# A change to a kernel

A Trainium2 kernel in Tile for eight cores. Each change is traced through the code before it is run; then its result is given, and at the end why.

## The inputs

From the reference program:

~~~python
D_MODEL = 1024
BATCH = 1
SEQ = 256
DEPTH = 1
HEAD_DIM = 64
N_Q_HEADS = D_MODEL // HEAD_DIM
N_KV_HEADS = N_Q_HEADS // 4
Q_PER_KV = N_Q_HEADS // N_KV_HEADS
ATTN_WIDTH = N_Q_HEADS * HEAD_DIM
KV_WIDTH = N_KV_HEADS * HEAD_DIM
WINDOW = 128
ATTN_BLOCK = 128
ROPE_THETA = 10000.0
CONV_WIDTH = D_MODEL
CONV_KERNEL = 3
N_BRANCH = 2
IN_WIDTH = ATTN_WIDTH + 2 * KV_WIDTH + 3 * CONV_WIDTH + N_BRANCH * D_MODEL
N_EXPERTS = 32
TOP_K = 4
D_FF = D_MODEL
SWIGLU_LIMIT = 7.0
SWIGLU_ALPHA = 1.702
MOE_BLOCK = 128
RMS_EPS = 1e-5
kernel_name = "hybrid_swa_shortconv_moe_block"
_drawn_inputs = setup_float32
def setup_float32(seed: int = 0) -> dict:
    key = jax.random.key(0)
    ks = jax.random.split(key, 20)
    f32 = jnp.float32
    nrm = lambda k, shape, s: jax.random.normal(k, shape, f32) * s
    L = DEPTH
    return {
        "x": nrm(ks[0], (BATCH, SEQ, D_MODEL), 1.0),
        "g_mix": 1.0 + nrm(ks[1], (L, D_MODEL), 0.02),
        "w_in": nrm(ks[2], (L, D_MODEL, IN_WIDTH), D_MODEL ** -0.5),
        "b_in": nrm(ks[3], (L, IN_WIDTH), 0.02),
        "sinks": nrm(ks[4], (L, N_Q_HEADS), 0.5),
        "w_conv": nrm(ks[5], (L, CONV_KERNEL, CONV_WIDTH), CONV_KERNEL ** -0.5),
        "w_attn_o": nrm(ks[6], (L, ATTN_WIDTH, D_MODEL), ATTN_WIDTH ** -0.5),
        "w_conv_o": nrm(ks[7], (L, CONV_WIDTH, D_MODEL), CONV_WIDTH ** -0.5),
        "w_out": nrm(ks[8], (L, D_MODEL, D_MODEL), D_MODEL ** -0.5),
        "g_ffn": 1.0 + nrm(ks[9], (L, D_MODEL), 0.02),
        "w_router": nrm(ks[10], (L, D_MODEL, N_EXPERTS), D_MODEL ** -0.5),
        "b_router": nrm(ks[11], (L, N_EXPERTS), 0.01),
        "w_gate": nrm(ks[12], (L, N_EXPERTS, D_MODEL, D_FF), D_MODEL ** -0.5),
        "b_gate": nrm(ks[13], (L, N_EXPERTS, D_FF), 0.02),
        "w_up": nrm(ks[14], (L, N_EXPERTS, D_MODEL, D_FF), D_MODEL ** -0.5),
        "b_up": nrm(ks[15], (L, N_EXPERTS, D_FF), 0.02),
        "w_down": nrm(ks[16], (L, N_EXPERTS, D_FF, D_MODEL), D_FF ** -0.5),
        "b_down": nrm(ks[17], (L, N_EXPERTS, D_MODEL), 0.02),
        "g_final": 1.0 + nrm(ks[18], (D_MODEL,), 0.02),
    }
def setup_float32(seed=0):
    import zlib
    import numpy as np
    out = dict(_drawn_inputs(seed))
    spreads = {}
    factors = {'sinks': 4.911, 'b_gate': 6.776, 'b_up': 8.0, 'b_down': 6.53, 'g_final': 2.902}
    for name, (base, spread) in spreads.items():
        noise = np.random.default_rng([zlib.crc32(name.encode()), seed]).standard_normal(out[name].shape)
        drawn = base * np.exp(spread * noise) if base else spread * noise
        out[name] = __import__('jax').numpy.asarray(drawn.astype(out[name].dtype))
    for name, factor in factors.items():
        out[name] = (out[name] * factor).astype(out[name].dtype)
    return out
def setup_inputs():
    return {k: jnp.asarray(v).astype(jnp.bfloat16) for k, v in setup_float32(0).items()}
~~~

## The kernel

This version passes the check below. Parts that the changes do not touch are left out, as marked.

~~~python
import math
import ml_dtypes
import numpy as np
from concourse import bass, mybir
from concourse.replica_groups import get_hbm_peer
ALL = ("core_a", "core_b", "hbm")
SWAP = ("hbm", "core_a", "core_b")
GROUPS = [list(range(8))]
BF = mybir.dt.bfloat16
F32 = mybir.dt.float32
OP = mybir.AluOpType
ACT = mybir.ActivationFunctionType
AX = mybir.AxisListType
CAP = 64
MORE = 256 - CAP
NWARM = 13
NCH = 4
CW = 1024 // NCH
def input_shard_spec():
    return {
        "sinks": (None, ALL),
        "w_conv": (None, None, ALL),
# ... lines 23 to 26 left out
        "w_gate": (None, ALL, None, None),
        "b_gate": (None, ALL, None),
        "w_up": (None, ALL, None, None),
        "b_up": (None, ALL, None),
        "w_down": (None, ALL, None, None),
        "b_down": (None, ALL, None),
    }
def rope_tables():
    inv = 10000.0 ** (-np.arange(32, dtype=np.float32) / 32)
    ang = np.arange(256, dtype=np.float32)[None, :] * inv[:, None].astype(np.float32)
    return np.concatenate([np.cos(ang), np.sin(ang)], axis=1).astype(ml_dtypes.bfloat16)
def kernel(tc, ins, outs):
# ... lines 39 to 49 left out
    ):
        n_ps = [0]
        def psum(shape, dt=F32):
            n_ps[0] += 1
            return pp.tile(shape, dt, name=f"ps{n_ps[0]}", tag="ps")
        half_s = (pid_s % 2) * 4
        pair_s = pid_s // 2
        def slot(name, shape, dt, tag):
            return wp.tile(shape, dt, name=name, tag=tag)
# ... lines 59 to 64 left out
        x = ap.tile([128, 2, 512], BF, name="x", tag="x4")
# ... lines 66 to 68 left out
        mrk = cp.tile([1, 2], F32, name="mrk")
        def wseg(off, dst, n=256):
            nc.sync.dma_start(out=dst, in_=w_in[:, bass.ds(half_s, 4), bass.ds(off, n)])
            return dst
# ... lines 73 to 79 left out
        tab32 = cp.tile([32, 512], BF, name="tab32")
# ... lines 81 to 83 left out
        wcb = wseg(pair_s * 256 + 1536, s1[:, 1])
        wga = wseg(pair_s * 256 + 4608, s2[:, 0])
        wgc = wseg(pair_s * 256 + 5632, s2[:, 1])
        wou = wp.tile([128, 8, 128], BF, name="wou")
        nc.sync.dma_start(out=wou[:], in_=ins["w_out"][0].rearrange("(p o) f -> p o f", p=128))
        snk = cp.tile([1, 2], BF, name="snk")
        nc.sync.dma_start(out=snk[:], in_=ins["sinks"][0].unsqueeze(0))
        wc3 = cp.tile([3, 128], BF, name="wc3")
        nc.sync.dma_start(out=wc3[:], in_=ins["w_conv"][0])
        one = cp.tile([128, 128], F32, name="one")
        nc.vector.memset(one[:], 1.0)
        mhalf = cp.tile([128, 2], F32, name="mhalf")
        nc.vector.memset(mhalf[:], -0.5)
        onesb = cp.tile([128, 256], BF, name="onesb")
        nc.vector.memset(onesb[:], 1.0)
        zero = cp.tile([128, 128], F32, name="zero")
        nc.vector.memset(zero[:], 0.0)
        warm = cp.tile([128, 512], BF, name="warm")
        nc.vector.memset(warm[:], 0.0)
        atl = cp.tile([128, 2], F32, name="atl")
        nc.scalar.activation(atl[:], mhalf[:], ACT.Exp)
        ident = cp.tile([128, 128], BF, name="ident")
        nc.gpsimd.affine_select(ident[:], one[:], pattern=[[-1, 128]], compare_op=OP.is_equal, fill=0.0, base=0, channel_multiplier=1)
        mask = cp.tile([128, 2, 128], BF, name="mask")
        nc.gpsimd.affine_select(mask[:, 0, :], zero[:], pattern=[[1, 128]], compare_op=OP.is_ge, fill=-1e9, base=-1, channel_multiplier=-1)
        nc.gpsimd.affine_select(mask[:, 1, :], zero[:], pattern=[[-1, 128]], compare_op=OP.is_ge, fill=-1e9, base=0, channel_multiplier=1)
        ltri = cp.tile([128, 128], BF, name="ltri")
        nc.gpsimd.affine_select(ltri[:], one[:], pattern=[[1, 128]], compare_op=OP.is_ge, fill=0.0, base=-1, channel_multiplier=-1)
        iot = cp.tile([128, CAP], F32, name="iot")
        nc.gpsimd.iota(iot[:], pattern=[[1, CAP]], base=0, channel_multiplier=0, allow_small_or_imprecise_dtypes=True)
        i32c = cp.tile([128, 32], F32, name="i32c")
        last_iota = nc.gpsimd.iota(i32c[:], pattern=[[1, 32]], base=0, channel_multiplier=0, allow_small_or_imprecise_dtypes=True)
        for st in ("e0", "e1", "e2", "c", "o"):
            tc.hold_ready_signals(GROUPS, last_iota.ins, stream=st)
        def keep_warm(n, after=()):
            pw_ = psum([128, 512])
            for _ in range(n):
                w_ = nc.tensor.matmul(pw_[:], warm[:, 0:128], warm[:], start=True, stop=True)
                for i in after:
                    tc.add_manual_dep(w_.ins, i.ins.name, sync, reason="keep warm")
        keep_warm(NWARM)
        snd = slot("snd", [128, 7, 256], BF, "w_up33")
        rcv = slot("rcv", [128, 7, 256], BF, "w_up32")
        def send(name, dst, src):
            with tc.collective(replica_groups=GROUPS, shared_outs=[dst], sems=1, stream=name) as cc:
                for arm in tc.SwitchCoreId([mybir.EngineType.Pool], n=128):
                    p = get_hbm_peer(arm.pa)
                    cc.remote_dma(dst, src, remote_sem=cc.sems[0], pid=p.peer_pid, routing_id=p.peer_routing_id, dma_engine_mask=p.peer_dma_mask)
                cc.wait_inc(cc.sems[0], bin(p.peer_dma_mask).count("1"), acquire=[dst])
        ss1 = ap.tile([128, 2], F32, name="ss1")
        junk = slot("junk", [128, 512], BF, "w_gate22")
        junkv = slot("junkv", [128, 512], BF, "w_gate23")
        nc.vector.scalar_tensor_tensor(junk[:], x[:, 0, :], 1.0, x[:, 0, :], OP.mult, OP.mult, accum_out=ss1[:, 0:1])
        nc.vector.scalar_tensor_tensor(junkv[:], x[:, 1, :], 1.0, x[:, 1, :], OP.mult, OP.mult, accum_out=ss1[:, 1:2])
        pid_g = nc.gpsimd.partition_id()
        brow = cp.tile([6, 128], BF, name="brow")
        bkv = cp.tile([1, 2, 64], BF, name="bkv")
        with tc.issue_after(last_iota.ins):
            nc.gpsimd.dma_start(out=brow[0:1, :], in_=b_in[:, bass.ds(pid_g * 128, 128)])
            nc.gpsimd.dma_start(
                out=brow[1:6, :],
                in_=b_in[:, 1536:].rearrange("a (s f) -> (a s) f", f=1024)[:, bass.ds(pid_g * 128, 128)],
            )
            nc.gpsimd.dma_start(
                out=bkv[:], in_=b_in[:, 1024:1536].rearrange("a (j f) -> a j f", j=2)[:, :, bass.ds((pid_g // 2) * 64, 64)]
            )
        ssp = ap.tile([128, 2], F32, name="ssp")
        send("e0", ssp[:], ss1[:])
        ms1 = ap.tile([128, 2], F32, name="ms1")
        rs1 = ap.tile([128, 2], F32, name="rs1")
        nc.vector.tensor_tensor(ms1[:], ssp[:], ss1[:], OP.add)
        nc.vector.tensor_scalar(ms1[:], ms1[:], 1.0 / 1024.0, 1e-5, OP.mult, OP.add)
        pw1 = nc.gpsimd.tensor_tensor(rs1[:], ms1[:], mhalf[:], OP.pow)
        half_v = (pid_v % 2) * 4
        psgt = psum([128, 8])
        for o in range(8):
            nc.tensor.matmul(psgt[:, o : o + 1], gr[0:1, o * 128 : (o + 1) * 128], onesb[0:1, 0:1], start=True, stop=True)
        gTf = cp.tile([128, 4], F32, name="gTf")
        nc.vector.tensor_copy(gTf[:], psgt[:, bass.ds(half_v, 4)])
        hT = slot("hT", [128, 4, 256], BF, "w_up31")
        xT = psum([128, 2, 4, 128], BF)
        for t in range(2):
            for o in range(4):
                nc.tensor.transpose(xT[:, t, o, :], x[:, t, o * 128 : (o + 1) * 128], ident[:])
        nc.vector.tensor_tensor(hT[:, :, 0:128], xT[:, 0], gTf[:].unsqueeze(2).to_broadcast([128, 4, 128]), OP.mult)
        for o in range(4):
            nc.scalar.activation(hT[:, o, 128:256], xT[:, 1, o], ACT.Copy, scale=gTf[:, o : o + 1])
        stream = []
        small = []
        nosync = mybir.DependencyInfo(mybir.DependencyClass.NoSync, mybir.DependencyReason.DATA)
        def bulk(t, src, after=(), split_last=False):
            n = src.shape[1] // 2
            parts = [slice(0, n), slice(n, 2 * n)]
            if split_last:
                cuts = [0, 2, 4, 5, 6, 8]
                parts = [slice(a, b) for a, b in zip(cuts, cuts[1:])]
            for part in parts:
                d = nc.sync.dma_start(out=t[:, part], in_=src[:, part])
                if part.start % n:
                    continue
                for w in after:
                    tc.add_manual_dep(d.ins, w.ins.name, nosync, reason="slot order")
                if len(stream) >= 4:
                    tc.add_manual_dep(d.ins, stream[-4].ins.name, sync, reason="pace")
                stream.append(d)
                if len(stream) % 2 and len(stream) > 4 and small:
                    dst, src2 = small.pop(0)
                    nc.sync.dma_start(out=dst, in_=src2)
        wg, wu, wd = {}, {}, {}
        def load_gate_up(e, nm, dst, after=()):
            src = ins[nm][0, e].rearrange("(p o) f -> p o f", p=128)
            for h in range(4):
                t = slot(f"{nm}{e}{h}", [128, 2, 1024], BF, f"{nm}{e}{h}")
                bulk(t, src[:, 2 * h : 2 * h + 2, :], after)
                dst[e, h] = t
        def load_down(c):
            for e in range(4):
                t = slot(f"w_down{e}{c}", [128, 8, CW], BF, f"{('w_gate', 'w_up')[c % 2]}{c // 2}{e}")
                src = ins["w_down"][0, e].rearrange("(f p) d -> p f d", p=128)[:, :, c * CW : (c + 1) * CW]
                bulk(t, src, split_last=(c == NCH - 1 and e == 3))
                wd[e, c] = t
        gfw = cp.tile([1, 1024], BF, name="gfw")
        gfo = cp.tile([1, 128], BF, name="gfo")
        wr = cp.tile([128, 32], BF, name="wr")
        brt = cp.tile([16, 32], BF, name="brt")
        bgr = cp.tile([32, 2, 128], BF, name="bgr")
        bdn = cp.tile([4, 1024], BF, name="bdn")
        gfr = cp.tile([1, 1024], BF, name="gfr")
        small += [
            (gfw[:], ins["g_ffn"][:]),
            (gfo[:], ins["g_ffn"][:, bass.ds((pid_s % 2) * 512 + pair_s * 128, 128)]),
            (wr[:], ins["w_router"][0]),
            (brt[:], ins["b_router"][0].partition_broadcast(16)),
            (bgr[:, 0, :], ins["b_gate"][0].rearrange("e (f m) -> (e f) m", m=128)),
            (bgr[:, 1, :], ins["b_up"][0].rearrange("e (f m) -> (e f) m", m=128)),
            (bdn[:], ins["b_down"][0]),
            (gfr[:], ins["g_final"][:].unsqueeze(0)),
        ]
        for e in range(2):
            load_gate_up(e, "w_gate", wg)
            load_gate_up(e, "w_up", wu)
        def exchange(name, every, mine, **pat):
            with tc.collective(replica_groups=GROUPS, shared_outs=[every], sems=1, stream=name) as cc:
                (recv,) = cc.sems
                inc = cc.remote_dma_broadcast_einops(every, mine, remote_sem=recv, **pat)
                cc.wait_inc(recv, inc, acquire=[every])
        pid_t = nc.tensor.partition_id()
        own_t = (pid_t % 2) * 128
        peer_t = 128 - own_t
        nc.vector.tensor_copy(s3[:, :, 0:64], wk0)
        selkk = cp.tile([64, 128], BF, name="selkk")
        for j in range(2):
            nc.vector.tensor_copy(selkk[:, 64 * j : 64 * j + 64], ident[0:64, 0:64])
        def peer_part(w, dyn=True):
            ps = psum([128, 256])
            for o in range(4):
                nc.tensor.matmul(ps[:], w[:, o, bass.ds(peer_t, 128)] if dyn else w[:, o, :], hT[:, o, :], start=(o == 0), stop=(o == 3))
            return ps
        hS = slot("hS", [128, 4, 256], BF, "w_gate20")
        def send_part(k, ps):
            if k in (2, 4):
                nc.vector.tensor_copy(snd[:, k, :], ps[:])
            else:
                nc.scalar.activation(snd[:, k, :], ps[:], ACT.Copy)
        send_part(0, peer_part(wq))
        send_part(1, peer_part(s3[:, :, 64:192], dyn=False))
        send("e1", rcv[:, 0:2], snd[:, 0:2])
        for k, w in enumerate((wcc, wcx, wcb)):
            send_part(2 + k, peer_part(w))
        dg = slot("dg", [128, 2, 128], F32, "w_gate22")
        psr = psum([128, 2, 128])
        for t in range(2):
            nc.vector.tensor_scalar(dg[:, t, :], ident[:], rs1[:, t : t + 1], None, OP.mult)
            nc.tensor.matmul(psr[:, t, :], one[:], dg[:, t, :], start=True, stop=True)
        rsb = slot("rsb", [128, 256], F32, "w_up23")
        nc.scalar.activation(rsb[:], psr[:].rearrange("p t k -> p (t k)"), ACT.Copy)
        for k, w in enumerate((wga, wgc)):
            send_part(5 + k, peer_part(w))
        sel4 = cp.tile([32, 4, 32], BF, name="sel4")
        nc.vector.tensor_copy(sel4[:], ident[0:32, 0:32].unsqueeze(1).to_broadcast([32, 4, 32]))
        pst0 = psum([128, 512])
        nc.tensor.matmul(pst0[:], sel4[:].rearrange("p a b -> p (a b)"), tab32[:], start=True, stop=True)
        tab = cp.tile([128, 512], BF, name="tab")
        nc.scalar.activation(tab[:], pst0[:], ACT.Copy)
        cos, sin = tab[:, 0:256], tab[:, 256:512]
        send("e2", rcv[:, 2:7], snd[:, 2:7])
        for o in range(4):
            nc.vector.scalar_tensor_tensor(
                hS[:, o, :].rearrange("p (t k) -> p t k", t=2), xT[:, :, o], gTf[:, o : o + 1], rsb[:].rearrange("p (t k) -> p t k", t=2), OP.mult, OP.mult
            )
        nc.vector.tensor_tensor(rcv[:, 0:2], rcv[:, 0:2], rsb[:].unsqueeze(1).to_broadcast([128, 2, 256]), OP.mult)
        for k in range(2, 7):
            nc.gpsimd.tensor_tensor(rcv[:, k, :], rcv[:, k, :], rsb[:], OP.mult)
        mark = nc.gpsimd.memset(mrk[:], 0.0)
        tc.keep_in_program_order(mark)
        for st in ("mg", "lg", "x2", "pk", "rn"):
            tc.hold_ready_signals(GROUPS, mark.ins, stream=st)
        psb0 = psum([128, 8], BF)
        nc.tensor.transpose(psb0[:, 0:6], brow[:], ident[0:6, 0:6])
        psb1 = psum([128, 1])
        for j in range(2):
            nc.tensor.matmul(psb1[64 * j : 64 * j + 64, :], bkv[0:1, 0, :], onesb[0:1, 0:1], start=True, stop=True)
        bc = cp.tile([128, 7], F32, name="bc")
        nc.vector.tensor_copy(bc[:, 0:1], psb0[:, 0:1])
        nc.vector.tensor_copy(bc[:, 2:7], psb0[:, 1:6])
        nc.vector.tensor_copy(bc[:, 1:2], psb1[:])
        bch = cp.tile([128, 2], F32, name="bch")
        nc.vector.tensor_scalar(bch[:], bc[:, 5:7], 0.5, None, OP.mult)
        def proj(w, k):
            ps = psum([128, 256])
            for o in range(4):
                nc.tensor.matmul(ps[:], w[:, o, bass.ds(own_t, 128)], hS[:, o, :], start=(o == 0), stop=False)
            nc.tensor.matmul(ps[:], ident[:], rcv[:, k, :], start=False, stop=True)
            return ps
        def proj_k():
            ps = psum([128, 256])
            for o in range(4):
                nc.tensor.matmul(ps[:], s3[:, o, 0:128], hS[:, o, :], start=(o == 0), stop=False)
            nc.tensor.matmul(ps[:], selkk[:], rcv[0:64, 1, :], start=False, stop=True)
            return ps
        rot = cp.tile([128, 2, 2, 32], BF, name="rot")
        idv = ident[:].rearrange("p (h j d) -> p h j d", h=2, j=2)
        nc.vector.tensor_scalar(rot[:, :, 0, :], idv[:, :, 1, :], -1.0, None, OP.mult)
        nc.vector.tensor_copy(rot[:, :, 1, :], idv[:, :, 0, :])
        rot = rot[:].rearrange("p h j d -> p (h j d)")
        qk = []
        qkp = slot("qkp", [128, 4, 256], BF, "w_gate21")
        rpp = slot("rpp", [128, 4, 256], F32, "w_gate22")
        for j in range(2):
            ps = proj_k() if j else proj(wq, 0)
            raw, r = qkp[:, 2 * j], qkp[:, 2 * j + 1]
            a, b = rpp[:, 2 * j], rpp[:, 2 * j + 1]
            nc.scalar.activation(raw, ps[:], ACT.Identity, bias=bc[:, j : j + 1])
            pr = psum([128, 256])
            nc.tensor.matmul(pr[:], rot, raw, start=True, stop=True)
            nc.vector.scalar_tensor_tensor(a, ps[:], bc[:, j : j + 1], cos, OP.add, OP.mult)
            nc.vector.tensor_tensor(b, pr[:], sin, OP.mult)
            nc.vector.tensor_tensor(r, a, b, OP.add)
            qk.append(r)
        qT, kT = qk
        v = ap.tile([128, 2, 64], BF, name="v")
        psv = psum([128, 2, 64])
        for t in range(2):
            tt = slice(t * 128, (t + 1) * 128)
            for o in range(4):
                nc.tensor.matmul(psv[:, t, :], hS[:, o, tt], s3[:, o, 128:192], start=(o == 0), stop=False)
            nc.tensor.matmul(psv[:, t, :], rcv[64:128, 1, tt], ident[64:128, 64:128], start=False, stop=False)
            nc.tensor.matmul(psv[:, t, :], onesb[0:1, 0:128], bkv[0:1, 1, :], start=False, stop=True)
        nc.scalar.activation(v[:], psv[:], ACT.Copy)
        pw = psum([128, 4], BF)
        nc.tensor.transpose(pw[:, 0:3], wc3[:], ident[0:3, 0:3])
        wcv = cp.tile([128, 3], F32, name="wcv")
        nc.vector.tensor_copy(wcv[:], pw[:, 0:3])
        sk = cp.tile([128, 2], F32, name="sk")
        psk = psum([128, 2])
        nc.tensor.matmul(psk[:], onesb[0:1, 0:128], snk[:], start=True, stop=True)
        nc.vector.tensor_copy(sk[:], psk[:])
        cvp = slot("cvp", [128, 4, 256], F32, "w_up21")
        cc_sb = cvp[:, 0]
        psc = proj(wcc, 2)
        nc.scalar.activation(cc_sb, psc[:], ACT.Identity, bias=bc[:, 3:4])
        sc = []
        mx = ap.tile([128, 2, 2], F32, name="mx")
        for h in range(2):
            s = psum([128, 3, 128])
            pb = slice(64 * h, 64 * h + 64)
            nc.tensor.matmul(s[:, 0, :], ident[:], mask[:, 1, :], start=True, stop=False)
            nc.tensor.matmul(s[:, 0, :], qT[pb, 0:128], kT[pb, 0:128], start=False, stop=True)
            nc.tensor.matmul(s[:, 1:3, :], ident[:], mask[:], start=True, stop=False)
            nc.tensor.matmul(s[:, 1:3, :], qT[pb, 128:256], kT[pb, :], start=False, stop=True)
            nc.vector.tensor_reduce(mx[:, h, 0:1], s[:, 0, :], axis=AX.X, op=OP.max)
            nc.vector.tensor_reduce(mx[:, h, 1:2], s[:, 1:3, :], axis=AX.XY, op=OP.max)
            sc.append(s)
        m = ap.tile([128, 2, 2], F32, name="m")
        skb = sk[:].unsqueeze(2).to_broadcast([128, 2, 2])
        nc.vector.scalar_tensor_tensor(m[:], mx[:], 0.125, skb, OP.mult, OP.max)
        nm_ = ap.tile([128, 2, 2], F32, name="nm")
        nc.vector.tensor_scalar(nm_[:], m[:], -1.0, None, OP.mult)
        esd = ap.tile([128, 2, 2], F32, name="esd")
        nc.vector.tensor_tensor(esd[:], skb, m[:], OP.subtract)
        den = ap.tile([128, 2, 2], F32, name="den")
        pr_ = slot("probs", [128, 2, 3, 128], BF, "w_gate23")
        for h in range(2):
            nc.scalar.activation(pr_[:, h, 0, :], sc[h][:, 0, :], ACT.Exp, bias=nm_[:, h, 0:1], scale=0.125, accum_out=den[:, h, 0:1])
            nc.scalar.activation(pr_[:, h, 1:3, :], sc[h][:, 1:3, :], ACT.Exp, bias=nm_[:, h, 1:2], scale=0.125, accum_out=den[:, h, 1:2])
        es = ap.tile([128, 2, 2], F32, name="es")
        nc.scalar.activation(es[:], esd[:], ACT.Exp)
        dn2 = ap.tile([128, 2, 2], F32, name="dn2")
        nc.vector.tensor_tensor(dn2[:], den[:], es[:], OP.add)
        rd = ap.tile([128, 2, 2], F32, name="rd")
        nc.vector.reciprocal(rd[:], dn2[:])
        psx = proj(wcx, 3)
        u = slot("u", [128, 258], F32, "w_up22")
        nc.gpsimd.memset(u[:, 0:2], 0.0)
        nc.vector.scalar_tensor_tensor(u[:, 2:258], psx[:], bc[:, 4:5], cc_sb, OP.add, OP.mult)
        y1 = cvp[:, 1]
        nc.vector.tensor_scalar(y1, u[:, 0:256], wcv[:, 0:1], None, OP.mult)
        y2 = cvp[:, 2]
        nc.vector.scalar_tensor_tensor(y2, u[:, 1:257], wcv[:, 1:2], y1, OP.mult, OP.add)
        y3 = cvp[:, 3]
        nc.vector.scalar_tensor_tensor(y3, u[:, 2:258], wcv[:, 2:3], y2, OP.mult, OP.add)
        psb = proj(wcb, 4)
        oc = ap.tile([128, 2, 256], BF, name="oc")
        oc_w = [nc.vector.scalar_tensor_tensor(oc[:, 1, :], psb[:], bc[:, 2:3], y3, OP.add, OP.mult)]
        co_all = ap.tile([128, 2, 8, 256], BF, name="co_all", tag="big8")
        c_all, o_all = co_all[:, 0], co_all[:, 1]
        exchange("c", c_all, oc[:, 1, :], repeat="R (a o) t -> S (R a) o t", sizes={"o": 8})
        pT = slot("pT", [128, 2, 3, 128], BF, "w_up20")
        po = psum([128, 256])
        for h in range(2):
            nc.vector.tensor_scalar(pr_[:, h, 0, :], pr_[:, h, 0, :], rd[:, h, 0:1], None, OP.mult)
            nc.vector.tensor_scalar(pr_[:, h, 1:3, :], pr_[:, h, 1:3, :], rd[:, h, 1:2], None, OP.mult)
            pt = psum([128, 3, 128], BF)
            for j in range(3):
                nc.tensor.transpose(pt[:, j, :], pr_[:, h, j, :], ident[:])
            if h == 0:
                nc.vector.tensor_copy(pT[:, h], pt[:])
            else:
                nc.scalar.activation(pT[:, h], pt[:], ACT.Copy)
            ob = slice(64 * h, 64 * h + 64)
            nc.tensor.matmul(po[ob, 0:128], v[:, 0, :], pT[:, h, 0, :], start=True, stop=True)
            nc.tensor.matmul(po[ob, 128:256], v[:, 0, :], pT[:, h, 1, :], start=True, stop=False)
            nc.tensor.matmul(po[ob, 128:256], v[:, 1, :], pT[:, h, 2, :], start=False, stop=True)
        oc_w.append(nc.scalar.activation(oc[:, 0, :], po[:], ACT.Copy))
        exchange("o", o_all, oc[:, 0, :], repeat="R (a o) t -> S (R a) o t", sizes={"o": 8})
        tg = []
        for k, w in ((0, wga), (1, wgc)):
            ps = proj(w, 5 + k)
            t = ap.tile([128, 256], F32, name=f"tg{k}")
            oc_w.append(nc.scalar.activation(t[:], ps[:], ACT.Tanh, scale=0.5, bias=bch[:, k : k + 1]))
            tg.append(t)
        atl3 = cp.tile([128, 1], F32, name="atl3")
        nc.scalar.activation(atl3[:], tg[1][:, 0:1], ACT.Copy)
        nc.scalar.activation(atl3[:], one[:, 0:1], ACT.Sqrt)
        load_gate_up(2, "w_gate", wg, oc_w)
        load_gate_up(2, "w_up", wu)
        load_gate_up(3, "w_gate", wg)
        sel16f = cp.tile([128, 16], F32, name="sel16f")
        nc.vector.tensor_reduce(sel16f[:], ident[:].rearrange("k (r a) -> k a r", a=16), axis=AX.X, op=OP.add)
        sel32 = cp.tile([128, 32], BF, name="sel32")
        nc.vector.memset(sel32[:], 0.0)
        nc.vector.tensor_copy(sel32[:, 0:16], sel16f[:])
        selx = cp.tile([128, 16], BF, name="selx")
        nc.vector.tensor_copy(selx[:], ident[:, bass.ds(pid_v * 16, 16)])
        iown = cp.tile([128, 4], F32, name="iown")
        nc.vector.tensor_copy(iown[:], i32c[:, bass.ds(pid_v * 4, 4)])
        xs = ap.tile([128, 2, 128], BF, name="xs")
        nc.vector.tensor_copy(xs[:], x[:, :, bass.ds((pid_v // 2) * 128, 128)])
        psx0 = psum([128, 2, 128], BF)
        for t in range(2):
            nc.tensor.transpose(psx0[:, t, :], xs[:, t, :], ident[:])
        xsT = ap.tile([128, 256], BF, name="xsT")
        nc.vector.tensor_copy(xsT[:], psx0[:].rearrange("p t k -> p (t k)"))
        gfTf = cp.tile([128, 8], F32, name="gfTf")
        psgf = psum([128, 9])
        for o in range(8):
            nc.tensor.matmul(psgf[:, o : o + 1], gfw[0:1, o::8], onesb[0:1, 0:1], start=True, stop=True)
        nc.tensor.matmul(psgf[:, 8:9], gfo[:], onesb[0:1, 0:1], start=True, stop=True)
        nc.vector.tensor_copy(gfTf[:], psgf[:, 0:8])
        gfof = cp.tile([128, 1], F32, name="gfof")
        nc.vector.tensor_copy(gfof[:], psgf[:, 8:9])
        wrg = cp.tile([128, 32], F32, name="wrg")
        nc.vector.tensor_scalar(wrg[:], wr[:], gfof[:, 0:1], None, OP.mult)
        gfin = cp.tile([128, 1024], BF, name="gfin")
        for k in range(2):
            psg0 = psum([128, 512])
            nc.tensor.matmul(psg0[:], onesb[0:1, 0:128], gfr[:, k * 512 : (k + 1) * 512], start=True, stop=True)
            nc.vector.tensor_copy(gfin[:, k * 512 : (k + 1) * 512], psg0[:])
        psbg = psum([128, 2, 32], BF)
        for k in range(2):
            nc.tensor.transpose(psbg[:, k, :], bgr[:, k, :], ident[0:32, 0:32])
        bgu = cp.tile([128, 2, 32], F32, name="bgu")
        nc.vector.tensor_copy(bgu, psbg[:])
        mm = []
        for k, w, src in ((1, wco, c_all), (0, wao, o_all)):
            ps = psum([128, 256])
            for r in range(8):
                py_w = [nc.tensor.matmul(ps[:], w[:, r, :], src[:, r, :], start=(r == 0), stop=(r == 7))]
            ma = ap.tile([128, 256], F32, name=f"ma{k}")
            nc.vector.scalar_tensor_tensor(ma[:], tg[k][:], 1.0, ps[:], OP.add, OP.mult)
            mm.append(ma)
        mg = ap.tile([128, 256], BF, name="mg")
        nc.vector.tensor_tensor(mg[:], mm[0][:], mm[1][:], OP.add)
        mg_all = ap.tile([128, 8, 256], BF, name="mg_all", tag="big4")
        exchange("mg", mg_all[:], mg[:], repeat="R (a o) t -> S (R a) o t", sizes={"o": 8})
        psd = psum([128, 256])
        for r in range(8):
            nc.tensor.matmul(psd[:], wou[:, r, :], mg_all[:, r, :], start=(r == 0), stop=(r == 7))
        x2T = ap.tile([128, 256], F32, name="x2T")
        nc.vector.scalar_tensor_tensor(x2T[:], psd[:], 0.5, xsT[:], OP.mult, OP.add)
        sq = ap.tile([128, 256], F32, name="sq")
        nc.scalar.activation(sq[:], x2T[:], ACT.Square)
        psl = psum([128, 2, 33])
        for t in range(2):
            ts = slice(t * 128, (t + 1) * 128)
            nc.tensor.matmul(psl[:, t, 0:32], x2T[:, ts], wrg[:], start=True, stop=True)
            nc.tensor.matmul(psl[:, t, 32:33], sq[:, ts], one[:, 0:1], start=True, stop=True)
        lgp = ap.tile([128, 2, 33], F32, name="lgp")
        nc.vector.tensor_copy(lgp[:], psl[:])
        lgg = ap.tile([128, 2, 33], F32, name="lgg")
        exchange("lg", lgg[:], lgp[:], rearrange="R (S a) t f -> S (R a) t f")
        x2b = ap.tile([128, 256], BF, name="x2b")
        nc.vector.tensor_copy(x2b[:], x2T[:])
        ps2 = psum([128, 2, 128], BF)
        for t in range(2):
            nc.tensor.transpose(ps2[:, t, :], x2b[:, t * 128 : (t + 1) * 128], ident[:])
        x2n = ap.tile([128, 2, 128], BF, name="x2n")
        nc.scalar.activation(x2n[:], ps2[:], ACT.Copy)
        x2r = slot("x2r", [128, 2, 8, 128], BF, "w_up33")
        exchange("x2", x2r[:], x2n[:], repeat="R p t f -> S p t R f")
        lgr = psum([16, 2, 33])
        nc.tensor.matmul(lgr[:], sel16f[:], lgg[:], start=True, stop=True)
        ms2 = ap.tile([16, 2], F32, name="ms2")
        raw_i = nc.vector.tensor_scalar(ms2[:], lgr[:, :, 32], 1.0 / 1024.0, 1e-5, OP.mult, OP.add)
        keep_warm(8, after=[raw_i])
        pk = ap.tile([16, 2, 9], F32, name="pk")
        sd2 = ap.tile([16, 2], F32, name="sd2")
        nc.scalar.activation(sd2[:], ms2[:], ACT.Sqrt)
        nc.vector.reciprocal(pk[:, :, 8], sd2[:])
        nc.scalar.activation(atl3[0:16, :], sd2[:, 0:1], ACT.Exp)
        lg = ap.tile([16, 2, 32], F32, name="lg")
        mx8 = ap.tile([16, 2, 8], F32, name="mx8")
        ix8 = ap.tile([16, 2, 8], mybir.dt.uint32, name="ix8")
        for t in range(2):
            nc.vector.scalar_tensor_tensor(lg[:, t, :], lgr[:, t, 0:32], pk[:, t, 8:9], brt[:], OP.mult, OP.add)
            nc.vector.max(mx8[:, t, :], lg[:, t, :])
            nc.vector.max_index(ix8[:, t, :], mx8[:, t, :], lg[:, t, :])
        nc.vector.tensor_copy(pk[:, :, 0:4], mx8[:, :, 0:4])
        nc.vector.tensor_copy(pk[:, :, 4:8], ix8[:, :, 0:4])
        pka = ap.tile([128, 2, 9], F32, name="pka")
        exchange("pk", pka[:], pk[:], repeat="R a t f -> S (R a) t f")
        x2a = ap.tile([128, 2, 1024], BF, name="x2a")
        for h in range(2):
            x2_w = nc.vector.tensor_copy(
                x2a[:].rearrange("p t (h b f) -> p t h b f", h=2, b=4)[:, :, h], x2r[:].rearrange("p t (b h) f -> p t h b f", h=2)[:, :, h]
            )
        ix8f = pka[:, :, 4:8]
        hit = ap.tile([128, 2, 4, 4], F32, name="hit")
        hit_i = nc.vector.tensor_tensor(
            hit[:], iown[:].unsqueeze(1).unsqueeze(3).to_broadcast([128, 2, 4, 4]), ix8f.unsqueeze(2).to_broadcast([128, 2, 4, 4]), OP.is_equal
        )
        tc.add_manual_dep(hit_i.ins, x2_w.ins.name, nosync, reason="order")
        selo = ap.tile([128, 2, 4], F32, name="selo")
        nc.vector.tensor_reduce(selo[:], hit[:], axis=AX.X, op=OP.add)
        selb = ap.tile([128, 2, 4], BF, name="selb")
        nc.vector.tensor_copy(selb[:], selo[:])
        psn = psum([1, 4])
        for t in range(2):
            nc.tensor.matmul(psn[:], onesb[:, 0:1], selb[:, t, :], start=(t == 0), stop=(t == 1))
        nmax = ap.tile([1, 1], F32, name="nmax")
        nc.vector.tensor_reduce(nmax[:], psn[:], axis=AX.X, op=OP.max)
        nint = ap.tile([1, 1], mybir.dt.int32, name="nint")
        nc.vector.tensor_copy(nint[:], nmax[:])
        count = nc.values_load(nint[0:1, 0:1], min_val=0, max_val=256)
        ed = ap.tile([128, 2, 4], F32, name="ed")
        raw_i = nc.vector.tensor_tensor(ed[:], pka[:, :, 0:4], pka[:, :, 0:1].to_broadcast([128, 2, 4]), OP.subtract)
        ew = ap.tile([128, 2, 4], F32, name="ew")
        nc.scalar.activation(ew[:], ed[:], ACT.Exp)
        pps = psum([128, 2, 4])
        nc.tensor.matmul(pps[:, 0, :], ltri[:], selb[:, 0, :], start=True, stop=True)
        nc.tensor.matmul(pps[:, 1, :], onesb[:, 0:128], selb[:, 0, :], start=True, stop=False)
        nc.tensor.matmul(pps[:, 1, :], ltri[:], selb[:, 1, :], start=False, stop=True)
        keep_warm(4)
        off = ap.tile([128, 2, 4], F32, name="off")
        nc.vector.tensor_scalar(off[:], selo[:], -1024.0, 1024.0, OP.mult, OP.add)
        pos = ap.tile([128, 2, 4], F32, name="pos")
        nc.vector.tensor_tensor(pos[:], pps[:], off[:], OP.add)
        oh = ap.tile([128, 2, 4, CAP], BF, name="oh")
        pg = ap.tile([128, 2, 4, CAP], BF, name="pg")
        for t in range(2):
            nc.vector.tensor_tensor(
                oh[:, t], iot[:].unsqueeze(1).to_broadcast([128, 4, CAP]), pos[:, t, :].unsqueeze(2).to_broadcast([128, 4, CAP]), OP.is_equal
            )
            nc.vector.tensor_scalar(pg[:, t], oh[:, t], pka[:, t, 8:9], None, OP.mult)
        hg = ap.tile([128, 8, 4 * CAP], BF, name="hg", tag="big4")
        for o2 in range(4):
            ps = psum([128, 2, 4 * CAP])
            for k in range(2):
                for t in range(2):
                    nc.tensor.matmul(ps[:, k, :], x2a[:, t, 2 * o2 + k :: 8], pg[:, t].rearrange("p e s -> p (e s)"), start=(t == 0), stop=(t == 1))
            if o2 % 2:
                for k in range(2):
                    nc.scalar.activation(hg[:, 2 * o2 + k, :], ps[:, k, :], ACT.Copy, scale=gfTf[:, 2 * o2 + k : 2 * o2 + k + 1])
            else:
                nc.vector.tensor_tensor(
                    hg[:, 2 * o2 : 2 * o2 + 2, :], ps[:], gfTf[:, 2 * o2 : 2 * o2 + 2].unsqueeze(2).to_broadcast([128, 2, 4 * CAP]), OP.mult
                )
        sw = ap.tile([128, 2], F32, name="sw")
        nc.vector.tensor_reduce(sw[:], ew[:], axis=AX.X, op=OP.add)
        rsw = ap.tile([128, 2], F32, name="rsw")
        nc.vector.reciprocal(rsw[:], sw[:])
        tw = ap.tile([128, 2, 4], F32, name="tw")
        nc.vector.tensor_tensor(tw[:], ew[:], rsw[:].unsqueeze(2).to_broadcast([128, 2, 4]), OP.mult)
        hw = ap.tile([128, 2, 4, 4], F32, name="hw")
        nc.vector.tensor_tensor(hw[:], hit[:], tw[:].unsqueeze(2).to_broadcast([128, 2, 4, 4]), OP.mult)
        ownw = ap.tile([128, 2, 4], F32, name="ownw")
        nc.vector.tensor_reduce(ownw[:], hw[:], axis=AX.X, op=OP.add)
        ownb = ap.tile([128, 2, 4], BF, name="ownb")
        nc.vector.tensor_copy(ownb[:], ownw[:])
        ownh = ap.tile([128, 2, 4], F32, name="ownh")
        nc.vector.tensor_scalar(ownh[:], ownw[:], 0.5, None, OP.mult)
        pwt = ap.tile([128, 2, 4, CAP], BF, name="pwt")
        for t in range(2):
            nc.vector.tensor_tensor(pwt[:, t], oh[:, t], ownh[:, t, :].unsqueeze(2).to_broadcast([128, 4, CAP]), OP.mult)
        pc = ap.tile([128, 2, 256], BF, name="pc")
        pst = psum([128, 2, 2, 128], BF)
        for g in range(2):
            for t in range(2):
                nc.tensor.transpose(pst[:, g, t, :], pwt[:, t, 2 * g : 2 * g + 2, :].rearrange("p e s -> p (e s)"), ident[:])
        nc.scalar.activation(pc[:].rearrange("p g t -> p (g t)"), pst[:].rearrange("p g t k -> p (g t k)"), ACT.Copy)
        psw = psum([4, 2, 128], BF)
        for t in range(2):
            nc.tensor.transpose(psw[:, t, :], ownb[:, t, :], ident[:])
        wT = ap.tile([4, 256], BF, name="wT")
        nc.scalar.activation(wT[:], psw[:].rearrange("p t k -> p (t k)"), ACT.Copy)
        load_gate_up(3, "w_up", wu, py_w)
        yx = ap.tile([128, 2, 1024], BF, name="yx")
        with tc.issue_after(mark.ins):
            nc.gpsimd.memset(yx[:], 0.0)
        wdx = ap.tile([128, 8, CW], BF, name="wdx", tag="x4")
        fbt = ap.tile([128, 4096], BF, name="fbt", tag="big8")
# ... lines 605 to 607 left out
        hgx = ap.tile([128, 8, MORE], BF, name="hgx")
        tmx = ap.tile([128, 4, MORE], F32, name="tmx")
        pcx = ap.tile([128, 2, 256], BF, name="pcx")
        ybx = ap.tile([128, 2, CW], BF, name="ybx")
        posx = ap.tile([128, 2], F32, name="posx")
        with tc.If(count > CAP, label="more"):
            with tc.For_i(0, 4, 1, hint_engines=()) as e:
# ... lines 615 to 630 left out
                for t in range(2):
                    nc.vector.tensor_scalar(pgx[:, t, :], ohx[:, t, :], posx[:, t : t + 1], None, OP.mult)
                    ps = psum([128, 2, 128], BF)
                    nc.tensor.transpose(ps[:, 0, :], pgx[:, t, 0:128], ident[:])
                    nc.tensor.transpose(ps[0 : MORE - 128, 1, :], pgx[:, t, 128:MORE], ident[:])
                    nc.vector.tensor_copy(pcx[:, 0, t * 128 : (t + 1) * 128], ps[:, 0, :])
                    nc.vector.tensor_copy(pcx[0 : MORE - 128, 1, t * 128 : (t + 1) * 128], ps[0 : MORE - 128, 1, :])
                with tc.For_i(0, 8, 1, hint_engines=()) as f:
                    pgu = []
                    for k, nm in enumerate(("w_gate", "w_up")):
# ... lines 641 to 647 left out
                        pgu.append(ps)
                    nc.vector.tensor_copy(posx[:], bgu[:, :, bass.ds(e * 8 + f, 1)].rearrange("p t o -> p (t o)"))
                    nc.vector.tensor_scalar(tmx[:, 0, :], pgu[0][:], posx[:, 0:1], 7.0, OP.add, OP.min)
                    nc.scalar.activation(tmx[:, 1, :], tmx[:, 0, :], ACT.Tanh, scale=0.5 * 1.702)
# ... lines 652 to 672 left out
        ewp = ap.tile([128, 4, 8, CAP], F32, name="ewp", tag="big8")
        for e in range(4):
            psg = []
            for dst in (wg, wu):
# ... lines 677 to 686 left out
                psg.append(ps)
            bb = [bgu[:, k, e * 8 : (e + 1) * 8].unsqueeze(2).to_broadcast([128, 8, CAP]) for k in range(2)]
            g1 = ewp[:, 0]
            nc.vector.tensor_tensor(g1, psg[0][:], bb[0], OP.add)
# ... lines 691 to 698 left out
            a = ap.tile([128, 8, CAP], BF, name=f"aT{e}")
# ... lines 700 to 704 left out
        atl2 = cp.tile([128, 1], F32, name="atl2")
        nc.scalar.activation(atl2[:], aT[3][:, 0, 0:1], ACT.Copy)
        nc.scalar.activation(atl2[:], one[:, 0:1], ACT.Sqrt)
        ssf = ap.tile([64, 3], F32, name="ssf")
        ss3 = ap.tile([64, 1], F32, name="ss3")
        msl = ap.tile([64, 1], F32, name="msl")
        rsl = ap.tile([64, 1], F32, name="rsl")
        rs3 = ap.tile([128, 2], F32, name="rs3")
        HEAD = (NCH - 1) * CW
# ... lines 714 to 718 left out
        atr = ap.tile([128, 3, 128], BF, name="atr")
        adT = ap.tile([128, 3, 256], BF, name="adT")
        dsel = cp.tile([128, 128], BF, name="dsel")
# ... lines 722 to 724 left out
        def open_acc(c):
            cs = slice(c * CW, (c + 1) * CW)
            acc[c] = [psum([128, CW]) for _ in range(2)]
            for t in range(2):
                nc.tensor.matmul(acc[c][t][:], wT[:, t * 128 : (t + 1) * 128], bdn[:, cs], start=True, stop=False)
                nc.tensor.matmul(acc[c][t][:], ident[:], yx[:, t, cs], start=False, stop=False)
                nc.tensor.matmul(acc[c][t][:], dsel[:], x2a[:, t, cs], start=False, stop=False)
        def down(ps, c, g, fk, end=7):
            for f, k in fk:
                nc.tensor.matmul(ps[64 * k : 64 * k + 64, :], aT[2 * g + k][:, f, :], wd[2 * g + k, c][:, f, :], start=(f == 0), stop=(f == (end if k else 7)))
        def evac(ps):
            yb = tp.tile([128, CW], BF, name="yb", bufs=3)
            nc.scalar.activation(yb[:], ps[:], ACT.Copy)
            return yb
        def combine(c, g, yb):
            for t in range(2):
                nc.tensor.matmul(acc[c][t][:], pc[:, g, t * 128 : (t + 1) * 128], yb[:], start=False, stop=(g == 1))
        def close_acc(c, dst):
            nc.vector.tensor_copy(dst[:, 0, :], acc[c][0][:])
            nc.scalar.activation(dst[:, 1, :], acc[c][1][:], ACT.Copy)
        both = [(f, k) for f in range(8) for k in range(2)]
        with tc.manual_schedule(engines={mybir.EngineType.PE}):
            open_acc(0)
            for c in range(NCH):
# ... lines 749 to 753 left out
                if not last:
# ... lines 755 to 758 left out
                    if c == 0:
                        pat = psum([128, 3, 128], BF)
                        for i in range(3):
                            nc.tensor.transpose(pat[64:128, i, :], aT[3][:, 5 + i, :], ident[:])
                        nc.vector.tensor_copy(atr[64:128], pat[64:128])
                    if c == 1:
# ... lines 765 to 771 left out
            tc.add_manual_dep(late.ins, stream[-3].ins.name, sync, reason="behind the weights")
# ... lines 773 to 786 left out
            def own(src):
                ps = psum([64, src.shape[-1]])
                for t in range(2):
                    nc.tensor.matmul(ps[32 * t : 32 * t + 32, :], sel32[:], src[:, t, :], start=True, stop=True)
                return ps
# ... lines 792 to 797 left out
        def spread(name, dst, src):
            with tc.collective(replica_groups=GROUPS, shared_outs=[dst], sems=1, stream=name) as cc:
                (recv,) = cc.sems
                inc = 0
                for t in range(2):
                    inc += cc.remote_dma_broadcast_einops(dst[:, t, :], src[32 * t : 32 * t + 16, :], remote_sem=recv, repeat="R a f -> S (R a) f")
                cc.wait_inc(recv, inc, acquire=[dst])
        junk2 = tp.tile([64, 512], BF, name="junk2", bufs=1)
        with tc.manual_schedule(engines={mybir.EngineType.DVE}):
# ... lines 807 to 818 left out
            def scale(eng, t, cs):
                xo = xg[:, t, cs]
                if eng is nc.scalar:
                    nc.scalar.activation(xo, xo, ACT.Copy, scale=rs3[:, t : t + 1])
                else:
                    nc.vector.tensor_scalar(xo, xo, rs3[:, t : t + 1], None, OP.mult)
            A, B = slice(0, 640), slice(640, 1024)
# ... lines 826 to 833 left out
~~~

## The check

Each version is built for the chip and then run in the instruction-level simulator with its race detector on. The run must end, and the outputs must be finite and agree with the reference within bounds. A version can fail by a data race, a semaphore race, a deadlock, NaN or inf, wrong values, a read of memory that it has not written, or a refusal by the build. The simulator fills memory that was never written with NaN and refuses most reads of bytes that still belong to an earlier tile. Tile gives a tile its slot at its first write; tiles of one tag take their slots in the order in which the code first writes them, while other ready work may be reordered; a deadlock over slots is found when the kernel is built.

## Change 1, to the kernel above

~~~diff
--- before.py
+++ after.py
@@ -206,7 +206,7 @@
         gfo = cp.tile([1, 128], BF, name="gfo")
         wr = cp.tile([128, 32], BF, name="wr")
         brt = cp.tile([16, 32], BF, name="brt")
-        bgr = cp.tile([32, 2, 128], BF, name="bgr")
+        bgr = cp.tile([8, 1024], BF, name="bgr")
         bdn = cp.tile([4, 1024], BF, name="bdn")
         gfr = cp.tile([1, 1024], BF, name="gfr")
         small += [
@@ -214,8 +214,8 @@
             (gfo[:], ins["g_ffn"][:, bass.ds((pid_s % 2) * 512 + pair_s * 128, 128)]),
             (wr[:], ins["w_router"][0]),
             (brt[:], ins["b_router"][0].partition_broadcast(16)),
-            (bgr[:, 0, :], ins["b_gate"][0].rearrange("e (f m) -> (e f) m", m=128)),
-            (bgr[:, 1, :], ins["b_up"][0].rearrange("e (f m) -> (e f) m", m=128)),
+            (bgr[0:4, :], ins["b_gate"][0]),
+            (bgr[4:8, :], ins["b_up"][0]),
             (bdn[:], ins["b_down"][0]),
             (gfr[:], ins["g_final"][:].unsqueeze(0)),
         ]
@@ -449,11 +449,11 @@
             psg0 = psum([128, 512])
             nc.tensor.matmul(psg0[:], onesb[0:1, 0:128], gfr[:, k * 512 : (k + 1) * 512], start=True, stop=True)
             nc.vector.tensor_copy(gfin[:, k * 512 : (k + 1) * 512], psg0[:])
-        psbg = psum([128, 2, 32], BF)
-        for k in range(2):
-            nc.tensor.transpose(psbg[:, k, :], bgr[:, k, :], ident[0:32, 0:32])
+        psbg = psum([128, 8, 8], BF)
+        for f in range(8):
+            nc.tensor.transpose(psbg[:, f, :], bgr[:, f * 128 : (f + 1) * 128], ident[0:8, 0:8])
         bgu = cp.tile([128, 2, 32], F32, name="bgu")
-        nc.vector.tensor_copy(bgu, psbg[:])
+        nc.vector.tensor_copy(bgu[:].rearrange("p k (e f) -> p k e f", f=8), psbg[:].rearrange("p f (k e) -> p k e f", k=2))
         mm = []
         for k, w, src in ((1, wco, c_all), (0, wao, o_all)):
             ps = psum([128, 256])
~~~

### Trace

1. The hunks in order.
Hunk 1: `bgr` goes from `[32, 2, 128]` BF (512 bytes per partition) to `[8, 1024]` BF (2048 bytes per partition), pool `cp`, its own tag.
Hunk 2: the two entries in `small` now write `bgr[0:4, :]` from `b_gate[0]` and `bgr[4:8, :]` from `b_up[0]`, with no rearrange.
Hunk 3: `psbg` goes from `[128, 2, 32]` BF to `[128, 8, 8]` BF, tag "ps". Two transposes become eight, with `ident[0:8, 0:8]`. The copy into `bgu` gets rearranged views on both sides.

2. Shapes of the DMAs. `b_gate` is (1, 32, 1024) in full, and the shard spec `"b_gate": (None, ALL, None)` splits dim 1 over eight cores, so `ins["b_gate"][0]` is [4, 1024]. The destination `bgr[0:4, :]` is [4, 1024], equal. `bgr[4:8, :]` is [4, 1024], equal to `b_up[0]`. The dtype is bf16 on both sides, so there is no cast on `nc.sync`. A DMA may write at partition 4; the start-quadrant matter concerns engine operands, and `brow[1:6, :]` already shows a DMA at partition 1. A row is 2048 bytes contiguous. The k of each DMA is 4, which the Trainium skill's DMA page derives from the slowest dims; the remaining increments are posted by the sequencer, and Tile waits for the full 16. Both shapes are legal.

3. How many entries of `small` are popped, and when? The list still has eight entries in the same order: gfw, gfo, wr, brt, bgr gate, bgr up, bdn, gfr. `bulk` pops one when `len(stream) % 2 and len(stream) > 4`. Each `bulk` call without `split_last` appends once: parts are slice(0, n) and slice(n, 2n), and the second has `part.start % n == 0`. With `src.shape[1] = 2`, n = 1, and every start modulo 1 is 0, so each gate/up tile appends twice. Two experts by two weights by four tiles by two parts gives 32 appends before `exchange`. Pops fall at stream lengths 5, 7, 9, 11, 13, 15, 17, 19. So bgr's pair goes at 13 and 15, and all eight are traced before hunk 3. The bytes of `bgr` are written, in program order, ahead of the transposes, and Tile tracks that read after write.

4. Are all bytes of `bgr` read also written? The transposes read `bgr[:, f*128:(f+1)*128]`, eight partitions, f = 0 columns 0..127, f = 4 columns 512..639, f = 7 columns 896..1023. Rows 0..3 come from the gate DMA and rows 4..7 from the up DMA, all 1024 columns. Every byte has a writer.

5. The transposes. Input is [8 partitions, 128], the identity is `ident[0:8, 0:8]`, output is [128, 8], and `psbg[:, f, :]` is [128, 8] BF. Row and identity both start at partition 0 and have K = 8. Output dtype BF equals input dtype BF, as the transposes require. The earlier `brow` transpose has six rows and the same form, with `ident[0:6, 0:6]`.

6. PSUM writes of two-byte elements. The skill's PSUM page says a transpose of 2-byte elements writes two slots at a time as one word, correct where the step is unit, runs are even and start on a 4-byte boundary. Output f starts at byte 16f: 0, 64 for f = 4, 112 for f = 7, all multiples of 4. The run length is 8, even. Each element lands at its own address. The total is 128 bytes per partition, inside one 2 KiB bank.

7. Can eight transposes into one bank hurt each other? A transpose clears the bank's has_written bits and overwrites only its own slots; the data of earlier outputs stays, and nothing accumulates in `psbg`. All eight come from TensorE with row tile 0, in queue order; the outputs are disjoint columns. K = 8 sits in row group 0 for each, so no two different row tiles meet. The DVE copy waits for all of them by Tile's dependency on the tile `psbg`. No collision follows.

8. The values. Transpose f gives psbg[m, f, r] = bgr[r, f*128 + m]. For r = e, this is b_gate[e, f*128 + m]; for r = 4 + e, b_up[e, f*128 + m]. The copy reads `"p f (k e) -> p k e f"` with k = 2: index r = 4k + e, so k = 0 is gate and k = 1 is up. The destination `bgu[:].rearrange("p k (e f) -> p k e f", f=8)` has index k, e*8 + f. So bgu[m, k, 8e + f] = bias_k[e, 128f + m].
Before: row e*8 + f of `"e (f m) -> (e f) m"` with m = 128 held bias[e, 128f + m], and the transpose put it at bgu[m, k, e*8 + f]. Test: e = 0, f = 0 is bias[0, m] both ways; e = 2, f = 5 is column 21, bias[2, 640 + m] both ways; e = 3, f = 7 is column 31, bias[3, 896 + m] both ways. The contents are identical.

9. Is the copy legal on VectorE? The source view in PSUM, element steps: partition; k step 4 count 2; e step 1 count 4; f step 8 count 8. That is the partition dim plus three free dims. The destination: k step 32, e step 8, f step 1; k and e merge, though without merging it is also three free dims. Is a partition plus three dims accepted? The SBUF page states an operand is a 4-D tensor layout; `hit[:]` with `[128, 2, 4, 4]` and broadcasts is an existing `tensor_tensor` operand of that rank, and the `x2a` copy has five view dims of which the last two may merge (h fixed by `[:, :, h]`, leaving p, t, b, f, three free dims). So a `tensor_copy` with three free dims exists in the passing code, on the same engine. The reads of bf16 in PSUM at 2-byte offsets such as byte 2 (e = 1) are element-aligned, and the PSUM page gives 2-byte reads there as correct. The output is F32 in SBUF, no narrow PSUM write. Shapes match: [128, 2, 4, 8] both.

10. Does grouping `(k e)` split properly? psbg's last dim is 8 = 2 times 4, named k=2, e inferred 4. The destination's 32 = e times f with f=8, e inferred 4. Both rearranges resolve.

11. SBUF space. `bgr` grows from 512 to 2048 bytes per partition, growth 1536 bytes. Large tiles: twelve or more gate/up tags of 4 KiB each; some tiles of the `wp` pool stand in left-out lines (among 59 to 83), so no sum is formed here. The weight tags alone: 4 experts by 2 by 4 tiles at 4096 bytes is 32 tags, 131072 bytes. Others seen: big8 8192, big4 4096, `yx` 4096, `x2a` 4096, `gfin` 2048, `fbt` shares big8, `hgx` 3072, `tmx` 3072, `wou` 2048. Those leave a margin against about 208 KiB that the printed lines do not settle; small constants `gfr`, `gfw`, `bdn` are 2048 each. The growth is 1.5 KiB, which stays the open item.

12. Slots of the "ps" tag. `psbg` is still one tile of one bank, first written at the same place in code order, read once by the copy. No additional tile of "ps" is taken. Six more transposes lengthen its hold only briefly; they wait on the bgr DMAs, as the two did before. Is there a cycle? The DMAs sit on the sync queue at stream lengths 13 and 15, needing only weight tags without waiting on PE work, as before. The order in that queue is unchanged.

13. Readers of `bgu`: `bgu[:, k, e*8:(e+1)*8]` and `bgu[:, :, bass.ds(e*8 + f, 1)]`. Shape and layout are unchanged by step 8. No other printed line names `bgr` or `psbg`.

14. Weighing. The riskiest new access is the permuted read of `psbg` by one `tensor_copy`; it closes by the index identity in step 8 and by the rank in step 9. The transposes close on 16-byte even runs. What remains is unseen SBUF space and an unseen rank limit, both small. The forecast is that the version passes.

Verdict before the run: it passes the check (chance of passing: 90 in 100).

### Result

The version passed the check.

## Why change 1 passed

A near version deadlocked:

~~~text
concourse.bass_interp.DeadlockException: Deadlock detected!
Tile snd_192 (needed by I-445, InstActivation from kernel.py::247) is waiting for a slot of tag 'w_up33' of pool 'wts' (bufs=1); all of that tag's slots are held by bgr_374.
Tile w_down33_1996 (needed by I-1998, InstDMACopy from kernel.py::181) is waiting for a slot of tag 'w_up13' of pool 'wts' (bufs=1); all of that tag's slots are held by w_up13_430.
If the tiles on a line above must be live at the same time, raise bufs= for their tag or give some of them another tag.
[cut]
~~~

From that version to this one:

~~~diff
--- before.py
+++ after.py
@@ -207,5 +207,5 @@
         wr = cp.tile([128, 32], BF, name="wr")
         brt = cp.tile([16, 32], BF, name="brt")
-        bgr = slot("bgr", [8, 1024], BF, "w_up33")
+        bgr = cp.tile([8, 1024], BF, name="bgr")
         bdn = cp.tile([4, 1024], BF, name="bdn")
         gfr = cp.tile([1, 1024], BF, name="gfr")
~~~

The placement of `bgr` was the easiest thing to get wrong. Its DMAs are traced inside `bulk`, before any `send_part`, but its transposes come only after the attention part. `bgr = cp.tile([8, 1024], BF, name="bgr")` gives it a tag shared with no other printed tile, so this long life blocks nobody.

The near version put it on `"w_up33"`, the tag of `snd`. Tiles of one tag get the slot in the order of first writes (the stated Tile rule), so `bgr` took the single slot. The message says so: `snd_192`, needed by I-445, waits while `bgr_374` holds all slots. I-445 is likely the first `send_part`, as `nc.scalar.activation(snd[:, k, :], ps[:], ACT.Copy)` fits.

From the code, the release cannot come. `psbg` has tag "ps", whose tiles are first written in code order, after those of `proj`, which read `rcv`; `rcv` is acquired in `send` behind this core's own transfer from `snd`, and that `snd` is stuck. The line about `w_down33_1996` likely only follows: expert 1's weights in `w_up13_430` are not yet finished with.

Values hold too: `"p f (k e) -> p k e f"` into `"p k (e f) -> p k e f"` leaves `bgu[m, k, 8e + f]` as bias_k[e, 128f + m].

On a chip. No chip run of this version is shown, and a pass in the simulator leaves that open.

The trace in hindsight. The forecast was right. Step 8 decides the values: e = 2, f = 5 is column 21 and feature 640 + m in both layouts. Steps 1 and 12 cover the slot risk: an own tag for `bgr`, no extra "ps" tile, and no new wait on the sync queue. Step 12 never carries the tag through the first-write order, which the near run shows to be the sharp edge.

Step 3 is false in "appends once": both starts, 0 and n, give remainder 0, so a call appends twice. The step's later count of 32 and the pops at 13 and 15 stand.

Step 11 rested on left-out pool lines; the build settles that the extra 1536 bytes fit. The pass also settles step 9's doubt about rank for the simulator's build.

To carry over. When a tile is loaded early and read late, check its tag: if it shares a one-slot tag, see whether the next tile of that tag is needed before the late read can run.
